# A change to a kernel

A Trainium2 kernel in Tile. Each change is traced through the code before it is run; then its result is given, and at the end why.

## The inputs

From the reference program:

~~~python
D_MODEL = 1024
BATCH = 1
SEQ = 512
DEPTH = 2
N_EVEN = (DEPTH + 1) // 2
N_ODD = DEPTH // 2
EPS = 1e-6
GLA_HEADS = 4
GLA_DK = 64
GLA_DV = 128
GLA_RANK = 16
GLA_TAU = 16.0
GLA_CHUNK = 64
GLA_QK = GLA_HEADS * GLA_DK
GLA_V = GLA_HEADS * GLA_DV
SWA_HEADS = 8
SWA_KV_HEADS = 2
SWA_HEAD_DIM = 64
SWA_GROUP = SWA_HEADS // SWA_KV_HEADS
WINDOW = 128
SWA_BLOCK = 128
SWA_Q = SWA_HEADS * SWA_HEAD_DIM
SWA_KV = SWA_KV_HEADS * SWA_HEAD_DIM
N_BUCKETS = 32
MAX_DISTANCE = 128
IN_SPLITS = (GLA_QK, GLA_QK, GLA_V, GLA_V, GLA_RANK, SWA_Q, SWA_KV, SWA_KV)
IN_COLS = GLA_QK + GLA_QK + GLA_V + GLA_V + GLA_RANK + SWA_Q + SWA_KV + SWA_KV
MIX_OUT = GLA_V + SWA_Q
POOL_WINDOWS = (2, 4, 8, 16)
POOL_GROUP = D_MODEL // 4
D_FF = 4 * D_MODEL
kernel_name = "hybrid_gla_swa_pool_adaln"
_drawn_inputs = setup_inputs
def setup_inputs(seed: int = 0) -> dict:
    key = jax.random.key(seed)
    ks = jax.random.split(key, 17)
    f32 = jnp.float32
    nrm = lambda k, s: jax.random.normal(k, s, f32)
    return {
        "x": nrm(ks[0], (BATCH, SEQ, D_MODEL)),
        "c": nrm(ks[1], (BATCH, D_MODEL)),
        "norm_w": 1.0 + 0.05 * nrm(ks[2], (DEPTH, 2, D_MODEL)),
        "ada_w": nrm(ks[3], (DEPTH, 2, D_MODEL, 3 * D_MODEL)) * (0.5 * D_MODEL ** -0.5),
        "ada_b": 0.01 * nrm(ks[4], (DEPTH, 2, 3 * D_MODEL)),
        "attn_w_in": nrm(ks[5], (N_EVEN, D_MODEL, IN_COLS)) * D_MODEL ** -0.5,
        "gla_w_gate": nrm(ks[6], (N_EVEN, GLA_RANK, GLA_QK)) * GLA_RANK ** -0.5,
        "gla_b_gate": 0.1 * nrm(ks[7], (N_EVEN, GLA_QK)),
        "gla_norm_w": 1.0 + 0.05 * nrm(ks[8], (N_EVEN, GLA_DV)),
        "attn_sinks": 0.5 * nrm(ks[9], (N_EVEN, SWA_HEADS)),
        "attn_w_out": nrm(ks[10], (N_EVEN, MIX_OUT, D_MODEL)) * MIX_OUT ** -0.5,
        "rel_bias": 0.5 * nrm(ks[11], (N_BUCKETS, SWA_HEADS)),
        "pool_w": nrm(ks[12], (N_ODD, 4, POOL_GROUP, POOL_GROUP)) * POOL_GROUP ** -0.5,
        "pool_scale": 1.0 + 0.1 * nrm(ks[13], (N_ODD, D_MODEL)),
        "mlp_w1": nrm(ks[14], (DEPTH, D_MODEL, D_FF)) * D_MODEL ** -0.5,
        "mlp_w2": nrm(ks[15], (DEPTH, D_FF, D_MODEL)) * D_FF ** -0.5,
        "final_norm_w": 1.0 + 0.05 * nrm(ks[16], (D_MODEL,)),
    }
def setup_inputs(seed=0):
    import zlib
    import numpy as np
    out = dict(_drawn_inputs(seed))
    spreads = {}
    factors = {'gla_b_gate': 7.136,
     'gla_norm_w': 7.063,
     'attn_sinks': 8.0,
     'rel_bias': 2.931,
     'pool_scale': 3.237}
    for name, (base, spread) in spreads.items():
        noise = np.random.default_rng([zlib.crc32(name.encode()), seed]).standard_normal(out[name].shape)
        drawn = base * np.exp(spread * noise) if base else spread * noise
        out[name] = __import__('jax').numpy.asarray(drawn.astype(out[name].dtype))
    for name, factor in factors.items():
        out[name] = (out[name] * factor).astype(out[name].dtype)
    return out
~~~

## The kernel

This version passes the check below. Parts that the changes do not touch are left out, as marked.

~~~python
import math
from contextlib import ExitStack
import numpy as np
import concourse.bass as bass
import concourse.tile as tile
from concourse import mybir
from concourse.masks import make_identity
from concourse._compat import with_exitstack
F32 = mybir.dt.float32
F32R = mybir.dt.float32r
I32 = mybir.dt.int32
AF = mybir.ActivationFunctionType
ALU = mybir.AluOpType
AX = mybir.AxisListType
P = 128
T = 512
D = 1024
ND = D // P
NT = T // P
FF = 4096
FC = 512
NFC = FF // FC
EPS = 1e-6
LR = 384
RAW = 1024
HALF = T // 2
PAD = 16
# ... lines 28 to 43 left out
def _bands():
    bands = np.zeros((P, 4, HALF), np.float32)
    starts = np.zeros((P, 4, PAD), np.float32)
    for g in range(4):
        w = 2 << g
        for s in range(P):
            bands[s, g, s : s + w] = 1.0 / w
            bands[s, g, s] -= 1.0
            for t in range(s, w - 1):
                starts[s, g, t] = 1.0 / (t + 1) - 1.0 / w
    return bands, starts
class _InOrder:
    def __init__(self, tc, engine):
        self.tc, self.engine = tc, engine
    def __getattr__(self, name):
        f = getattr(self.engine, name)
        return lambda *args, **kw: self.tc.keep_in_program_order(f(*args, **kw))
@with_exitstack
def trunk(ctx: ExitStack, tc: tile.TileContext, ins, out):
    nc = tc.nc
    V, S, G, TE = nc.vector, nc.scalar, nc.gpsimd, nc.tensor
    PSUM = bass.MemoryType.PSUM
    const = ctx.enter_context(tc.tile_pool(name="const", bufs=1))
    xpool = ctx.enter_context(tc.tile_pool(name="xpool", bufs=1))
    h_a = ctx.enter_context(tc.tile_pool(name="h_a", bufs=1))
    wraw = ctx.enter_context(tc.tile_pool(name="wraw", bufs=4))
    wsplit = ctx.enter_context(tc.tile_pool(name="wsplit", bufs=4))
    work = ctx.enter_context(tc.tile_pool(name="work", bufs=2))
    ps_mm = ctx.enter_context(tc.tile_pool(name="ps_mm", bufs=3, space=PSUM))
    ps_sc = ctx.enter_context(tc.tile_pool(name="ps_sc", bufs=2, space=PSUM))
    ps_tp = ctx.enter_context(tc.tile_pool(name="ps_tp", bufs=1, space=PSUM))
    ps_po = ctx.enter_context(tc.tile_pool(name="ps_po", bufs=1, space=PSUM))
    ps_ad = ctx.enter_context(tc.tile_pool(name="ps_ad", bufs=1, space=PSUM))
    uid = [0]
    def nm(s):
        uid[0] += 1
        return f"{s}_{uid[0]}"
    def mm_ps():
        return ps_mm.tile([P, 512], F32, tag="mm", name=nm("mm"))
    def sc_ps():
        return ps_sc.tile([P, 512], F32, tag="sc", name=nm("sc"))
    def tp_ps():
        return ps_tp.tile([P, 512], F32, tag="tp", name=nm("tp"))
    def po_ps():
        return ps_po.tile([P, 512], F32, tag="po", name=nm("po"))
    def ad_ps():
        return ps_ad.tile([P, 512], F32, tag="ad", name=nm("ad"))
    def wk(tag, shape, dt=F32, bufs=None):
        kw = {} if bufs is None else {"bufs": bufs}
        return work.tile(list(shape), dt, tag=tag, name=nm(tag), **kw)
    HALVES = (slice(0, HALF), slice(HALF, T))
    Q = _InOrder(tc, nc.sync)
    c_sb = const.tile([P, ND], F32, name="c_sb")
    Q.dma_start(c_sb, ins["c"][0].rearrange("(p k) -> p k", p=P))
    first = ExitStack()
    fpool = first.enter_context(tc.tile_pool(name="first", bufs=1))
    big = lambda name: fpool.tile([P, D], F32, tag="big", name=nm(name), bufs=14)
    wv00 = ins["ada_w"][0, 0].rearrange("(p k) n -> p k n", p=P)
    def ada_loads(j0, nj):
        w = nj * P
        kt_ = 1024 // (2 * w)
        tiles = []
        for k0 in range(0, ND, kt_):
            rv = big("adaw").rearrange("p (s k n) -> p s k n", s=2, k=kt_)
            for s in range(2):
                c0 = 1024 * s + j0 * P
                Q.dma_start(rv[:, s], wv00[:, k0 : k0 + kt_, c0 : c0 + w])
            tiles.append(rv)
        return tiles
# ... lines 113 to 116 left out
    ident = const.tile([P, P], F32, name="ident")
# ... lines 118 to 125 left out
    inv_d = const.tile([P, P], F32, name="inv_d")
    G.memset(inv_d, 1.0 / D)
    inv_v = const.tile([P, P], F32, name="inv_v")
    G.memset(inv_v, 1.0 / P)
    one_col = const.tile([P, 63], F32, name="one_col")
    G.memset(one_col, 0.0)
    G.memset(one_col[:, 31:32], 1.0)
    eps = const.tile([P, 1], F32, name="eps")
    G.memset(eps, EPS)
    S.preload_act_table_set("natural_log_exp_and_others")
    sc = const.tile([P, ND], F32, name="sc")
    ec = const.tile([P, ND], F32, name="ec")
    S.activation(ec, c_sb, AF.Exp, scale=-1.0)
    V.tensor_scalar(ec, ec, 1.0, None, op0=ALU.add)
    V.reciprocal(ec, ec)
    V.tensor_tensor(sc, c_sb, ec, op=ALU.mult)
    cols_b = const.tile([P, 96], F32, name="cols_b")
    cols_n = const.tile([P, 32], F32, name="cols_n")
    tp = tp_ps()[:, 0:P]
    TE.transpose(tp, rows_b, ident)
    S.copy(cols_b, tp[:, 0:96])
    V.tensor_scalar(cols_n, tp[:, 96:P], -0.5, None, op0=ALU.mult)
    cols_v = const.tile([P, 11], F32, name="cols_v")
    tp = po_ps()
    TE.transpose(tp[:, 0:11], rows_v, ident[0:11, 0:11])
    S.copy(cols_v, tp[:, 0:11])
    V.tensor_scalar(cols_v[:, 8:9], cols_v[:, 8:9], -0.5, None, op0=ALU.mult)
    gnw = cols_v[:, 8:9]
    bgate = lambda j: cols_v[:, 9 + j : 10 + j]
    x = [xpool.tile([P, T], F32, name=f"x{j}") for j in range(ND)]
    sqsum = {}
    def add_square(j, hf, n_, fast=False):
        new, xj = (lambda: wk("acc", (P, T))[:, 0:HALF]) if fast else (lambda: wk("sq", (P, HALF))), x[j][:, HALVES[hf]]
        if n_ == 0:
            sqsum[hf] = [wk("sqsum", (P, HALF))]
        elif n_ == 1 and fast:
            sqsum[hf].append(pp.tile([P, HALF], F32, tag="sqsum2", name=nm("sqsum2")))
        i = n_ % len(sqsum[hf])
        if n_ < len(sqsum[hf]) and (n_ == 0 or fast):
            S.activation(sqsum[hf][i], xj, AF.Square)
        else:
            sq = new()
            S.activation(sq, xj, AF.Square)
            e = V if i == 1 or n_ == ND - 1 else G
            e.tensor_tensor(sqsum[hf][i], sqsum[hf][i], sq, op=ALU.add)
        if n_ == ND - 1 and fast:
            V.tensor_tensor(sqsum[hf][0], sqsum[hf][0], sqsum[hf][1], op=ALU.add)
    def rsqrt2(ms, y0, u):
        S.activation(y0, ms, AF.Ln, bias=eps)
        S.activation(y0, y0, AF.Exp, scale=-0.5)
        S.activation(u, y0, AF.Square)
        V.scalar_tensor_tensor(u, ms, EPS, u, op0=ALU.add, op1=ALU.mult)
        V.scalar_tensor_tensor(u, u, 3.0, y0, op0=ALU.subtract, op1=ALU.mult)
        return u
    def rstd(hf, cols=HALF):
        ps = ad_ps()[:, 0:cols]
        if cols == HALF:
            TE.matmul(ps, inv_d, sqsum[hf][0], start=True, stop=True)
        else:
            for b in range(cols):
                TE.matmul(ps[:, b : b + 1], sqsum[hf][0][:, b * P : (b + 1) * P], inv_d[:, 0:1], start=True, stop=True)
        return rsqrt2(ps, wk("rs_y", (P, HALF))[:, 0:cols], wk("rs_u", (P, HALF))[:, 0:cols])
    mods = {}
    for l in range(2):
        for s in range(2):
            mods[l, s] = (const.tile([P, 24], F32, name=f"mod{l}{s}"), const.tile([P, ND], F32, name=f"amul{l}{s}"))
    ada_rows = const.tile([P, P], F32, name="ada_rows")
    G.memset(ada_rows, 0.0)
    def ada_sum(accs, m_view, b_view, n):
        ada_bias(ada_cross(accs, n), m_view, b_view)
    def ada_bias(ps, m_view, b_view):
        if len(m_view.shape) == 3:
            ps = ps.rearrange("p (s j) -> p s j", s=2)
        V.tensor_tensor(m_view, ps, b_view, op=ALU.add)
    def ada_cross(accs, n):
        ps = ad_ps()[:, 0:n]
        for j in range(n):
            for i, acc in enumerate(accs):
                TE.matmul(ps[:, j : j + 1], acc(j), one_col[:, 31:32], start=i == 0, stop=i == len(accs) - 1)
        return ps
    def ada_acc(acc, rv, sk, first):
        if first:
            V.tensor_scalar(acc, rv, sk, None, op0=ALU.mult)
        else:
            V.scalar_tensor_tensor(acc, rv, sk, acc, op0=ALU.mult, op1=ALU.add)
    def ada_cols(l, s, c0, share=1):
        mod, am = mods[l, s]
        acc = wk("acc", (P, T))
        wv = ins["ada_w"][l, s].rearrange("(p k) n -> p k n", p=P)
        for k0 in range(0, ND, 2):
            rt = wraw.tile([P, RAW], F32, tag="raw", name=nm("adaw"))
            rv = rt.rearrange("p (k n) -> p k n", k=2)
            nc.sync.dma_start(rv, wv[:, k0 : k0 + 2, c0 : c0 + 512])
            if k0 < ND - 2 * share:
                for k in range(2):
                    ada_acc(acc, rv[:, k], sc[:, k0 + k : k0 + k + 1], k0 + k == 0)
            else:
                for k in range(2):
                    S.mul(rv[:, k], rv[:, k], sc[:, k0 + k : k0 + k + 1])
                G.tensor_tensor(rv[:, 0], rv[:, 0], rv[:, 1], op=ALU.add)
                G.tensor_tensor(acc, acc, rv[:, 0], op=ALU.add)
        n_, o = c0 // 512, 8 * (2 * l + s)
        r = o + n_
        ps = ad_ps()[:, 0:P]
        for j in range(4):
            TE.matmul(ps[32 * j : 32 * j + 32], one_col[:, 31 - r : 63 - r], acc[:, j * P : (j + 1) * P],
                      start=True, stop=True)
        V.tensor_tensor(ada_rows, ada_rows, ps, op=ALU.add)
        if n_ == 5 or n_ == 3 and l == 0:
            n0 = 4 if l == 0 and n_ == 5 else 0
            ps = ad_ps()[:, 0 : 4 * (n_ + 1 - n0)]
            TE.matmul(ps, ada_rows, ident.rearrange("p (j c) -> p c j", c=32)[:, o + n0 : r + 1], start=True, stop=True)
            b0 = (l * 2 + s) * 24
            V.tensor_tensor(mod[:, 4 * n0 : 4 * n_ + 4], ps, cols_b[:, b0 + 4 * n0 : b0 + 4 * n_ + 4], op=ALU.add)
            if n0 == 0:
                b0 = (l * 2 + s) * 8
                V.scalar_tensor_tensor(am, mod[:, 8:16], 1.0, cols_n[:, b0 : b0 + 8], op0=ALU.add, op1=ALU.mult)
    def new_h(pool):
        return ([pool.tile([P, T], F32R, tag=f"hh{j}", name=nm("hh")) for j in range(ND)],
                [pool.tile([P, T], F32R, tag=f"hl{j}", name=nm("hl")) for j in range(ND)])
    def make_h(l, s, h, j, ts, rs, mix=False):
        mod, am = mods[l, s]
        t = wk("ht", (P, HALF))
        hj, lj, shift, scale = h[0][j][:, ts], h[1][j][:, ts], mod[:, j : j + 1], am[:, j : j + 1]
        if mix and j % 2:
            V.tensor_tensor(t, x[j][:, ts], rs, op=ALU.mult)
            S.activation(hj, t, AF.Identity, bias=shift, scale=scale)
            S.activation(t, t, AF.Identity, bias=shift, scale=scale)
            G.tensor_tensor(lj, t, hj.bitcast(F32), op=ALU.subtract)
        else:
            V.scalar_tensor_tensor(t, x[j][:, ts], scale, rs, op0=ALU.mult, op1=ALU.mult)
            S.activation(hj, t, AF.Identity, bias=shift)
            V.scalar_tensor_tensor(lj, t, shift, hj.bitcast(F32), op0=ALU.add, op1=ALU.subtract)
    spare = []
    turn = [0]
    def load_w(src, a, b, parts=1, lo=V):
        n = a * b
        rt = wraw.tile([P, RAW], F32, tag="raw", name=nm("w"))
        if parts == 1:
            nc.sync.dma_start(rt[:, :n].rearrange("p (a b) -> p a b", a=a), src)
        else:
            dst = rt[:, :n].rearrange("p (a c b) -> p a c b", a=a, c=parts)
            for i in range(parts):
                nc.sync.dma_start(dst[:, :, i], src[:, :, i])
        pool = wsplit
        if spare:
            turn[0] += 1
            if turn[0] % 6 >= 4:
                pool = spare[0]
        th = pool.tile([P, RAW], F32R, tag="wh", name=nm("wh"))
        tl = pool.tile([P, RAW], F32R, tag="wl", name=nm("wl"))
        S.copy(th[:, :n], rt[:, :n])
        lo.tensor_tensor(tl[:, :n], rt[:, :n], th[:, :n].bitcast(F32), op=ALU.subtract)
        return (
            th[:, :n].rearrange("p (a b) -> p a b", a=a),
            tl[:, :n].rearrange("p (a b) -> p a b", a=a),
        )
    def mm3(ps, wh, wl, ah, al, start, stop):
        TE.matmul(ps, wh, ah, start=start, stop=False)
        TE.matmul(ps, wh, al, start=False, stop=False)
        TE.matmul(ps, wl, ah, start=False, stop=stop)
    def x_update(j, ps, g, ts=slice(0, T)):
        V.scalar_tensor_tensor(x[j][:, ts], ps, g, x[j][:, ts], op0=ALU.mult, op1=ALU.add)
    def down_halves(tiles, ah, al, g, ks, between, squares=True):
        for hf, ts in enumerate(HALVES):
            for j in range(ND):
# ... lines 292 to 307 left out
    V, S, G, TE = [_InOrder(tc, e) for e in (V, S, G, TE)]
    def w_loads(j0, nj):
        tiles = []
        for j in range(j0, j0 + nj):
            rt = big("w")
            Q.dma_start(rt[:, 0:768], w_in[:, j, 1552:2320])
            tiles.append(rt)
        return tiles
    def w_hi(raws):
        his = []
        for rt in raws:
            th = wsplit.tile([P, RAW], F32R, tag="wh", name=nm("wh"))
            S.copy(th[:, 0:768], rt[:, 0:768])
            his.append(th)
        return his
    def w_lo(raws, his):
        los = []
        for rt, th in zip(raws, his):
            tl = wsplit.tile([P, RAW], F32R, tag="wl", name=nm("wl"))
            G.tensor_tensor(tl[:, 0:768], rt[:, 0:768], th[:, 0:768].bitcast(F32), op=ALU.subtract)
            los.append(tl)
        return los
    def ada_on_dve(rvs, ks, acc, first):
        kt_ = ND // len(rvs)
        for k in ks:
            ada_acc(acc, rvs[k // kt_][:, :, k % kt_], sc[:, k : k + 1], first and k == ks[0])
    def ada_on_act(rvs, acc):
        for k in range(2):
            S.mul(rvs[0][:, :, k], rvs[0][:, :, k], sc[:, k : k + 1])
        G.tensor_tensor(acc, rvs[0][:, :, 0], rvs[0][:, :, 1], op=ALU.add)
    def ada_psum(nj, acc):
        return ada_cross([lambda j: acc[:, j // nj, j % nj * P : (j % nj + 1) * P]], 2 * nj)
    def ada_mod(j0, nj, ps):
        some = lambda t: t.rearrange("p (s j) -> p s j", s=2)[:, :, j0 : j0 + nj]
        ada_bias(ps, some(mod00[:, 0:16]), some(cols_b[:, 0:16]))
        js = slice(j0, j0 + nj)
        V.scalar_tensor_tensor(am00[:, js], mod00[:, 8 + j0 : 8 + j0 + nj], 1.0, cols_n[:, js],
                               op0=ALU.add, op1=ALU.mult)
    new_acc = lambda nj: wk("acc", (P, T))[:, : 2 * nj * P].rearrange("p (s n) -> p s n", s=2)
    acc = new_acc(1)
    ada_on_dve(ada_first, range(ND), acc, True)
    ss = fpool.tile([P, NT], F32, name="ss")
    sy = fpool.tile([P, NT], F32, name="sy")
# ... lines 351 to 353 left out
    def x_in(tb, js):
        for j in js:
            TE.transpose(tps[j][:, tb * P : (tb + 1) * P], xin[tb][:, j * P : (j + 1) * P], ident)
    def rs_bcast(tb):
        TE.matmul(rs00[:, tb * P : (tb + 1) * P], ss[:, tb : tb + 1].broadcast_to([P, P]), ident, start=True, stop=True)
    def x_copy(j, e):
        e(x[j], tps[j])
    def rms_of(t0, t1, between=None):
        s_, y_ = ss[:, t0:t1], sy[:, t0:t1]
        V.tensor_scalar(s_, s_, 1.0 / D, EPS, op0=ALU.mult, op1=ALU.add)
        S.activation(y_, s_, AF.Ln)
        S.activation(y_, y_, AF.Exp, scale=-0.5)
        if between:
            between()
        V.tensor_tensor(s_, s_, y_, op=ALU.mult)
        V.tensor_tensor(s_, s_, y_, op=ALU.mult)
        V.scalar_tensor_tensor(s_, s_, 3.0, y_, op0=ALU.subtract, op1=ALU.mult)
# ... lines 371 to 374 left out
        S.activation(sqx, xin[tb], AF.Square, accum_out=ss[:, tb : tb + 1])
# ... lines 376 to 384 left out
    def x_scaled(j):
        xr[j] = fpool.tile([P, T], F32, tag="xr", name=nm("xr"), bufs=4)
        V.tensor_tensor(xr[j], x[j], rs00, op=ALU.mult)
    def h_parts(j):
        S.activation(hh[j], xr[j], AF.Identity, bias=mod00[:, j : j + 1], scale=am00[:, j : j + 1])
        S.activation(xr[j], xr[j], AF.Identity, bias=mod00[:, j : j + 1], scale=am00[:, j : j + 1])
    def h_lo(j):
        G.tensor_tensor(hl[j], xr[j], hh[j].bitcast(F32), op=ALU.subtract)
# ... lines 393 to 395 left out
    def load_stage(i):
        if 0 < i < n:
            loads[i] = ada_loads(*stages[i])
        if i < n:
            raws[i] = w_loads(*stages[i])
    def qkv(i, k_):
        j0, nj = stages[i]
        his, los = parts[i]
        for j in range(j0, j0 + nj):
            w, a = ((his, hh), (los, hh), (his, hl))[k_]
            for c in range(6):
                TE.matmul(qkv_ps[c], w[j - j0][:, c * P : (c + 1) * P], a[j], start=j == 0 and k_ == 0,
                          stop=j == ND - 1 and k_ == 2)
# ... lines 409 to 413 left out
    def split_w(i):
        his = w_hi(raws[i])
        parts[i] = (his, w_lo(raws[i], his))
    def x_late(j):
        tps.append(ad_ps())
        for tb in range(NT):
            x_in(tb, (j,))
        x_copy(j, V.tensor_copy)
    split_w(0)
    x_copy(2, S.copy)
    for i, (j0, nj) in enumerate(stages):
# ... lines 425 to 427 left out
        if more:
            n0, nn = stages[i + 1]
            rvs = loads[i + 1]
            acc, acc2 = new_acc(nn), fpool.tile([P, T], F32, tag="acc2", name=nm("acc2"), bufs=2)
# ... lines 432 to 461 left out
    V, S, G, TE = nc.vector, nc.scalar, nc.gpsimd, nc.tensor
    first.close()
    with ExitStack() as st:
        gp_ = st.enter_context(tc.tile_pool(name="gla", bufs=1))
        gw = st.enter_context(tc.tile_pool(name="gla_w", bufs=2))
        swa_stack = ExitStack()
        sp = swa_stack.enter_context(tc.tile_pool(name="swa", bufs=1, side="right"))
        sw = swa_stack.enter_context(tc.tile_pool(name="swa_w", bufs=2, side="right"))
        relb = sp.tile([33, 8], F32, name="relb")
        V.memset(relb, -1e30)
        G.dma_start(relb[0:32], ins["rel_bias"])
        buck = sw.tile([P, T], F32, tag="pT", name="buck")[0:33, 0:LR]
        G.dma_start(buck, ins["bucket_rows"])
        sink_in = sp.tile([P, 8], F32, name="sink_in")
        G.dma_start(sink_in, ins["attn_sinks"][0].partition_broadcast(P))
        sink = sp.tile([P, 8], F32, name="sink")
# ... lines 478 to 480 left out
        wgate = gp_.tile([16, 256], F32, name="wgate")
        G.dma_start(wgate, ins["gla_w_gate"][0])
        caus = gp_.tile([P, 2, P], F32, name="caus")
        G.memset(caus, 1.0)
        G.affine_select(out=caus, in_=caus, compare_op=ALU.is_ge, fill=0.0, base=0,
                        pattern=[[0, 2], [1, P]], channel_multiplier=-1)
# ... lines 487 to 489 left out
        rb = sw.tile([P, T], F32, tag="pT", name="rb")[0:8, 0:LR]
# ... lines 491 to 493 left out
        bias = [sp.tile([P, 4, 256], F32, name=f"bias{i}") for i in range(2)]
# ... lines 495 to 499 left out
        q2 = [sp.tile([P, T], F32R, name=f"q2_{i}") for i in range(8)]
        kh = [sp.tile([P, T], F32R, name=f"kh{i}") for i in range(2)]
        kl = [sp.tile([P, T], F32R, name=f"kl{i}") for i in range(2)]
# ... lines 503 to 516 left out
        vT = sw.tile([P, T], F32, tag="pT", name="vT")
# ... lines 518 to 521 left out
        sv = sp.tile([P, NT, P], F32, name="sv")
        V.tensor_copy(sv.rearrange("p a b -> p (a b)"), tp)
        osw = [gp_.tile([P, T], F32, name=f"osw{i}") for i in range(4)]
        def swa(n, kv):
# ... lines 526 to 529 left out
            s_sb = sw.tile([P, 4, 256], F32, tag="s", name=nm("s"))
# ... lines 531 to 538 left out
            m = sw.tile([P, 4], F32, tag="m", name=nm("m"))
            V.tensor_reduce(m, s_sb[:, :, lo:], axis=AX.X, op=ALU.max)
            V.tensor_tensor(m, m, sink[:, hs], op=ALU.max)
            es = sw.tile([P, 4], F32, tag="es", name=nm("es"))
            V.tensor_tensor(es, sink[:, hs], m, op=ALU.subtract)
            V.tensor_scalar(m, m, -1.0, None, op0=ALU.mult)
            den = sw.tile([P, 4], F32, tag="den", name=nm("den"))
# ... lines 546 to 555 left out
            for kb in kbs:
# ... lines 557 to 559 left out
                pT = sw.tile([P, T], F32, tag="pT", name=nm("pT"))
# ... lines 561 to 566 left out
        def proj(tiles, c0, m=P):
            ps = mm_ps()
            for k in range(ND):
                wh, wl, kk = tiles[k]
                mm3(ps[0:m], wh[:, kk, c0 : c0 + m], wl[:, kk, c0 : c0 + m], hh[k], hl[k], k == 0, k == ND - 1)
            return ps
        def load_cols(c0, n, per):
            by = []
            for k0 in range(0, ND, per):
                wh, wl = load_w(w_in[:, k0 : k0 + per, c0 : c0 + n], per, n, lo=G)
                by += [(wh, wl, i) for i in range(per)]
            return by
        def load_w_pair(i):
            by = []
            for k0 in (0, 4):
                src = w_in[:, k0 : k0 + 4, 0:512].rearrange("p k (b n) -> p k b n", b=2)
                wh, wl = load_w(src[:, :, :, i * P : (i + 1) * P], 4, 256, 2, lo=G)
                by += [(wh, wl, ii) for ii in range(4)]
            return by
        b_ = [gp_.tile([P, T], F32, name=f"b{i}") for i in range(2)]
        qt = [gp_.tile([P, T], F32, name=f"gq{i}") for i in range(2)]
        kt = [gp_.tile([P, T], F32, name=f"gk{i}") for i in range(2)]
        dec = [gp_.tile([P, 8], F32, name=f"dec{i}") for i in range(2)]
        kn = gp_.tile([P, NT, 256], F32, name="kn")
        gv = [gp_.tile([P, T], F32, name=f"gv{i}") for i in range(NT)]
        wt = {}
        def gates():
            t = load_cols(1536, 16, 8)
            glr = gw.tile([P, T], F32, tag="gm", name="glr")[0:16]
            S.copy(glr, proj(t, 0, 16)[0:16])
            wt["qk", 0] = load_w_pair(0)
            for i in range(2):
                ps = mm_ps()
                TE.matmul(ps, wgate[:, i * P : (i + 1) * P], glr, start=True, stop=True)
                e = gw.tile([P, T], F32, tag="ga", name=nm("ga"))
                S.activation(e, ps, AF.Abs, bias=bgate(i))
                mn = gw.tile([P, T], F32, tag="gm", name=nm("gm"))
# ... lines 604 to 610 left out
        def q_block(i):
            e = gw.tile([P, T], F32, tag="ga", name=nm("ge"))
            S.activation(e, b_[i], AF.Exp, scale=1.0 / 16)
            V.scalar_tensor_tensor(qt[i], proj(wt["qk", i], 0), 0.125, e, op0=ALU.mult, op1=ALU.mult)
            bl = b_[i].rearrange("p (n c) -> p n c", c=64)[:, :, 63:64]
            S.activation(dec[i], bl.rearrange("p n c -> p (n c)"), AF.Exp, scale=1.0 / 16)
        def k_block(i):
            e = gw.tile([P, T], F32, tag="gm", name=nm("ge"))
            S.activation(e, b_[i], AF.Exp, scale=-1.0 / 16)
            V.tensor_tensor(kt[i], proj(wt["qk", i], P), e, op=ALU.mult)
            if i == 0:
                wt["qk", 1] = load_w_pair(1)
        def k_end(i):
            e = gw.tile([P, T], F32, tag="ga", name=nm("ke"))
            V.tensor_tensor(e.rearrange("p (n c) -> p n c", c=64), kt[i].rearrange("p (n c) -> p n c", c=64),
                            dec[i].unsqueeze(2).broadcast_to([P, 8, 64]), op=ALU.mult)
            tp = mm_ps()
            for tb in range(NT):
                TE.transpose(tp[:, tb * P : (tb + 1) * P], e[:, tb * P : (tb + 1) * P], ident)
            S.copy(kn[:, :, i * P : (i + 1) * P], tp.rearrange("p (a b) -> p a b", a=NT))
# ... lines 631 to 668 left out
        h_b = ctx.enter_context(tc.tile_pool(name="h_b", bufs=1, side="right"))
        lp = late.enter_context(tc.tile_pool(name="late", bufs=1, side="right"))
        lw = late.enter_context(tc.tile_pool(name="late_w", bufs=2, side="right"))
        gg = lp.tile([P, 4, T], F32, name="gg")
        def gg_block(i):
            if i == 0:
                wt["g", 1] = load_cols(1280, 256, 4)
            S.activation(gg[:, i % 2 * 2 + i // 2], proj(wt["g", i // 2], i % 2 * P), AF.Silu)
        oh, ol = new_h(h_a)
        carry = [None]
        def gla_intra(tb):
            ts_ = slice(tb * P, (tb + 1) * P)
            aT = lw.tile([P, 4, P], F32, tag="aT", name=nm("aT"))
            G.memset(aT, 0.0)
            for o in range(2):
                ps = sc_ps().rearrange("p (h i) -> p h i", h=4)
                for i in range(2):
                    TE.matmul(ps[:, i], kt[i][rows2[o], ts_], qt[i][rows2[o], ts_], start=True, stop=True)
                V.copy_predicated(aT[:, 2 * o : 2 * o + 2], caus.bitcast(I32), ps[:, 0:2])
            return aT
        def gla_state(tb):
            state = carry[0]
            states = [state]
            for cc in range(2):
# ... lines 693 to 701 left out
                new = gw.tile([P, 256], F32, tag="state", name=nm("state"), bufs=4)
# ... lines 703 to 713 left out
        def gla_out(tb, aT, inter):
            ts_ = slice(tb * P, (tb + 1) * P)
            on = lw.tile([P, T], F32, tag="on", name=nm("on"))
            sq = gw.tile([P, T], F32, tag="ga", name=nm("osq"))
# ... lines 718 to 733 left out
            rs = rsqrt2(pm, gw.tile([P, T], F32, tag="gm", name=nm("gy")), gw.tile([P, T], F32, tag="ga", name=nm("gu")))
# ... lines 735 to 743 left out
        def swa_out(jp):
            wh, wl = load_w(w_out[:, 4:8, jp * 256 : jp * 256 + 256], 4, 256, lo=G)
            for j in (2 * jp, 2 * jp + 1):
                ps = mm_ps()
                cs = slice(j % 2 * P, (j % 2 + 1) * P)
                for i in range(4):
                    mm3(ps, wh[:, i, cs], wl[:, i, cs], oh[4 + i], ol[4 + i], i == 0, i == 3)
                x_update(j, ps, mod00[:, 16 + j : 17 + j])
# ... lines 752 to 768 left out
        def h_half(hf):
            rs = rstd(hf)
            for j in range(ND):
                make_h(0, 1, h, j, HALVES[hf], rs)
        down_halves(tiles, lambda i: oh[i], lambda i: ol[i], mod00[:, 16:24], 4, h_half)
        late.close()
    gp = ctx.enter_context(tc.tile_pool(name="mlp", bufs=2))
    spare.append(ctx.enter_context(tc.tile_pool(name="wsplit2", bufs=2)))
    class Mlp:
        def __init__(self, l, h):
            self.h, self.gate = h, mods[l, 1][0][:, 16:24]
            self.w1 = ins["mlp_w1"][l].rearrange("(k p) f -> p k f", p=P)
            self.w2 = ins["mlp_w2"][l].rearrange("(f p) d -> p f d", p=P)
        def new_g(self):
            return (gp.tile([P, 4, T], F32R, tag="gh", name=nm("gh")), gp.tile([P, 4, T], F32R, tag="gl", name=nm("gl")))
        def act(self, g, f, ts, ps):
            gh, gl = g
            r = gp.tile([P, T], F32, tag="r", name=nm("r"))[:, 0 : ts.stop - ts.start]
            S.activation(r, ps, AF.Relu)
            S.activation(gh[:, f, ts], r, AF.Square)
            V.tensor_tensor(r, r, r, op=ALU.mult)
            V.tensor_tensor(gl[:, f, ts], r, gh[:, f, ts].bitcast(F32), op=ALU.subtract)
        def load_first(self, lo):
            self.gs = [self.new_g(), self.new_g()]
            self.first = {(fp, k0): load_w(self.w1[:, k0 : k0 + 4, 256 * fp : 256 * fp + 256], 4, 256, lo=lo)
                          for fp in range(3) for k0 in (0, 4)}
        def up_part(self, ps, f, k, ts):
            (hh, hl), (wh, wl) = self.h, self.first[f // 2, k // 4 * 4]
            cs = slice(f % 2 * P, (f % 2 + 1) * P)
            mm3(ps, wh[:, k % 4, cs], wl[:, k % 4, cs], hh[k][:, ts], hl[k][:, ts], k == 0, k == ND - 1)
        def up_half(self, hf, wide, banks):
            ts = HALVES[hf]
            for fs in [range(wide)] + [[f] for f in range(wide, 6)]:
                pss = [banks()[:, 0:HALF] for f in fs]
                for k in range(ND):
                    for ps, f in zip(pss, fs):
                        self.up_part(ps, f, k, ts)
                for ps, f in zip(pss, fs):
                    self.act(self.gs[f // 4], f % 4, ts, ps)
        def up(self, c, g=None):
            hh, hl = self.h
            f0 = 2 if g else 0
            g = g or self.new_g()
            for f in range(f0, 4):
                if f % 2 == 0:
# ... lines 814 to 825 left out
        def down(self, c, g):
            gh, gl = g
            for j in range(ND):
                if j % 2 == 0:
                    wh, wl = load_w(self.w2[:, 4 * c : 4 * c + 4, j * P : j * P + 256], 4, 256)
                ps = mm_ps()
                cs = slice(j % 2 * P, (j % 2 + 1) * P)
                for f in range(4):
                    mm3(ps, wh[:, f, cs], wl[:, f, cs], gh[:, f], gl[:, f], f == 0, f == 3)
                x_update(j, ps, self.gate[:, j : j + 1])
        def middle(self, last, filler):
            gs = self.gs
            for c in range(1, NFC):
                g = self.up(c, gs[1] if c == 1 else None)
                if c > 1:
                    gs.append(g)
                if c - 1 < last:
                    self.down(c - 1, gs[c - 1])
                filler(c)
    def filler0(c):
        if c == 7:
            pool_load()
        if c <= 6:
            ada_cols(1, 0, 512 * (c - 1))
            ada_cols(1, 1, 512 * (c - 1))
    pool_stack = ExitStack()
    pp = pool_stack.enter_context(tc.tile_pool(name="poolm", bufs=1))
    gs = const.tile([P, ND], F32, name="gs")
    mod10, am10 = mods[1, 0]
    band_h = pp.tile([P, 4, HALF], F32R, name="band_h")
    first_h = pp.tile([P, 4, PAD], F32R, name="first_h")
    first_l = pp.tile([P, 4, PAD], F32R, name="first_l")
    shift_w = pp.tile([P, 4, 256], F32, name="shift_w")
    shift_h = pp.tile([P, ND], F32R, name="shift_h")
    shift_l = pp.tile([P, ND], F32R, name="shift_l")
    pw_h, pw_l, u_h, u_l, u_parts, u_ps = {}, {}, {}, {}, {}, {}
    four = [0]
    def bank4():
        four[0] += 1
        return (sc_ps, sc_ps, tp_ps, po_ps)[(four[0] - 1) % 4]()
    def h_tile(i, hi, name):
        return h_a.tile([P, T], F32R, tag=f"{'hh' if hi else 'hl'}{i}", name=nm(name))
    def pool_load():
        rt = wraw.tile([P, RAW], F32, tag="raw", name=nm("band"))
# ... lines 870 to 872 left out
        rt = wraw.tile([P, RAW], F32, tag="raw", name=nm("band"))
# ... lines 874 to 876 left out
        V.tensor_tensor(first_l, rv, first_h.bitcast(F32), op=ALU.subtract)
# ... lines 878 to 881 left out
        for g in range(4):
            if g % 2 == 0:
                rt = wraw.tile([P, RAW], F32, tag="raw", name=nm("pw"))
# ... lines 885 to 898 left out
    part = lambda lo, j: h1[lo][j][:, HALVES[1]]
    def pool_a(hf, j):
        V.scalar_tensor_tensor(part(1, j), x[j][:, HALVES[hf]], am10[:, j : j + 1], part(0, j).bitcast(F32),
                               op0=ALU.mult, op1=ALU.subtract)
    def pool_in(hf, g):
        ps = u_ps[hf, g] = bank4()
        for b in range(2):
            tb, o = slice(b * P, (b + 1) * P), ps[:, 256 * b : 256 * b + 256]
            for j in (2 * g, 2 * g + 1):
                a_h, a_l = part(0, j)[:, tb], part(1, j)[:, tb]
                TE.matmul(o, a_h, pw_h[j], start=j % 2 == 0, stop=False)
                TE.matmul(o, a_h, pw_l[j], start=False, stop=False)
                TE.matmul(o, a_l, pw_h[j], start=False, stop=j % 2 == 1)
    def pool_scale_u(hf, g):
        ps, rs = u_ps[hf, g], rs_u[hf]
        th, tl = h_tile(4 * hf + g, True, "uh"), h_tile(4 * hf + g, False, "ul")
        for b in range(2):
            o = ps[:, 256 * b : 256 * b + 256]
            V.scalar_tensor_tensor(o, o, rs[:, b : b + 1], shift_w[:, g], op0=ALU.mult, op1=ALU.add)
            u_h[2 * hf + b, g], u_l[2 * hf + b, g] = [t_[:, 256 * b : 256 * b + 256] for t_ in (th, tl)]
        S.copy(th, ps)
        u_parts[hf, g] = th, tl
    def pool_lo_u(hf, g):
        th, tl = u_parts[hf, g]
        V.tensor_tensor(tl, u_ps[hf, g], th.bitcast(F32), op=ALU.subtract)
    def pool_out(hf, n):
        g, b0 = n // 2, 2 * hf
        cs = slice(n % 2 * P, (n % 2 + 1) * P)
        ps = out_ps[hf, n] = bank4()[:, 0:HALF]
        mms = []
        for u in (u_h, u_l):
            mms.append((ps, u[b0, g][:, cs], band_h[:, g]))
        if hf:
            for u in (u_h, u_l):
                mms.append((ps[:, 0:PAD], u[b0 - 1, g][:, cs], band_h[:, g, P : P + PAD]))
        else:
            for u, r in ((u_h, first_h), (u_h, first_l), (u_l, first_h)):
                mms.append((ps[:, 0:PAD], u[0, g][:, cs], r[:, g]))
        for u in (u_h, u_l):
            mms.append((ps[:, P:HALF], u[b0 + 1, g][:, cs], band_h[:, g, 0:P]))
        for i, (o, lhs, rhs) in enumerate(mms):
            TE.matmul(o, lhs, rhs, start=i == 0, stop=i == len(mms) - 1)
    mlp0 = Mlp(0, h)
    mlp0.load_first(V)
    alternate = [0]
    def tp_po():
        alternate[0] += 1
        return (po_ps, tp_ps)[alternate[0] % 2]()
    for hf in range(2):
        mlp0.up_half(hf, 2, tp_po)
    mlp0.middle(6, filler0)
    h1 = new_h(h_b)
    mlp1 = Mlp(1, h1)
    out_ps, rs_u, rs_h, down_ps, up_ps, counts = {}, {}, {}, {}, {}, {}
    turn[0] = -1
    tiles, again = [[load_w(mlp0.w2[:, 24:32, j * P : (j + 1) * P], 8, P, lo=G) for j in js] for js in (range(ND), range(2))]
    mlp1.load_first(G)
    def nth(*key):
        counts[key] = counts.get(key, -1) + 1
        return counts[key]
    def s_down(hf, j, part):
        ts, (wh, wl) = HALVES[hf], (again if hf and j < 2 else tiles)[j]
        if part != "b":
            down_ps[hf, j] = mm_ps()[:, 0:HALF]
        for f in {"": range(8), "a": range(4), "b": range(4, 8)}[part]:
            gh, gl = mlp0.gs[6 + f // 4]
            mm3(down_ps[hf, j], wh[:, f], wl[:, f], gh[:, f % 4, ts], gl[:, f % 4, ts], f == 0, f == 7)
    def s_x(hf, j, _):
        x_update(j, down_ps[hf, j], mlp0.gate[:, j : j + 1], HALVES[hf])
        add_square(j, hf, nth("x", hf))
        S.mul(part(0, j), x[j][:, HALVES[hf]], am10[:, j : j + 1])
    def s_y(hf, n, _):
        x_update(n, out_ps[hf, n], gs[:, n : n + 1], HALVES[hf])
        add_square(n, hf, nth("y", hf), True)
    def s_r(hf, *_):
        rs_u[hf] = rstd(hf, 2)
    def s_R(hf, *_):
        rs_h[hf] = rstd(hf)
    def s_f(hf, f, part):
        if part != "b":
            up_ps[hf, f] = mm_ps()[:, 0:HALF]
        for k in {"": range(8), "a": range(4), "b": range(4, 8)}[part]:
            mlp1.up_part(up_ps[hf, f], f, k, HALVES[hf])
    steps = {
        "d": s_down, "x": s_x, "y": s_y, "r": s_r, "R": s_R, "f": s_f,
        "a": lambda hf, j, _: pool_a(hf, j),
        "u": lambda hf, g, _: pool_in(hf, g),
        "s": lambda hf, g, _: pool_scale_u(hf, g),
        "t": lambda hf, g, _: pool_lo_u(hf, g),
        "b": lambda hf, n, _: pool_out(hf, n),
        "h": lambda hf, j, _: make_h(1, 1, h1, j, HALVES[hf], rs_h[hf], True),
        "g": lambda hf, f, _: mlp1.act(mlp1.gs[f // 4], f % 4, HALVES[hf], up_ps[hf, f]),
    }
    E = mybir.EngineType
    with tc.manual_schedule(engines={E.PE, E.DVE, E.Activation}):
        for step in ("dA0 xA0 aA0 dA1 xA1 aA1 dA2 xA2 aA2 uA0 dA3 xA3 aA3 dA4 xA4 aA4 uA1 dA5 xA5 aA5 dA6 xA6 aA6 uA2 "
            "dA7 xA7 aA7 dB2 rA uA3 "
            "sA0 sA1 tA0 dB3 xB2 sA2 tA1 bA0 sA3 tA2 yA0 aB2 dB4a tA3 "
            "bA2 bA1 xB3 yA2 yA1 dB4b aB3 bA4 bA3 yA4 yA3 dB5a xB4 bA6 bA5 yA6 yA5 aB4 dB5b bA7 yA7 uB1 "
            "xB5 dB6 RA aB5 dB7 xB6 aB6 hA0 hA1 hA2 uB2 dB0 xB7 aB7 hA3 hA4 hA5 uB3 dB1 xB0 aB0 hA6 hA7 "
            "xB1 aB1 fA0 rB uB0 fA1 gA0 "
            "sB1 sB2 tB1 bB2 sB3 tB2 yB2 fA2a gA1 "
            "bB4 sB0 tB3 yB4 bB3 yB3 fA2b tB0 bB6 bB5 yB6 yB5 fA3a gA2 bB0 bB7 yB0 yB7 fA3b bB1 yB1 "
            "fA4 gA3 RB fA5 gA4 hB0 hB1 hB2 hB3 gA5 hB4 hB5 hB6 hB7 "
        ).split():
            steps[step[0]]("AB".index(step[1]), int(step[2:3] or 0), step[3:])
    pool_stack.close()
    mlp1.up_half(1, 3, mm_ps)
    fp = ctx.enter_context(tc.tile_pool(name="fin", bufs=2))
    fwb = fp.tile([P, D], F32, name="fwb", bufs=1)
    nc.sync.dma_start(fwb, ins["final_norm_w"].partition_broadcast(P))
    ss = fp.tile([P, 24], F32, name="ss", bufs=1)
    outs = {}
    def finish(hf, j):
        for tb in (2 * hf, 2 * hf + 1):
            if j % 4 == 0:
                outs[tb, j // 4] = sc_ps() if j < 4 else (tp_ps if tb % 2 else po_ps)()
            TE.transpose(outs[tb, j // 4][:, j % 4 * P : (j % 4 + 1) * P], x[j][:, tb * P : (tb + 1) * P], ident)
            if j in (3, 6, 7):
                c, c0, c1 = {3: (0, 0, 512), 6: (1, 0, 384), 7: (2, 384, 512)}[j]
                S.activation(wk("acc", (P, T))[:, c0:c1], outs[tb, j // 4][:, c0:c1], AF.Square,
                             accum_out=ss[:, 4 * tb + c : 4 * tb + c + 1])
            if j == ND - 1:
                r, y = ss[:, 16 + tb : 17 + tb], ss[:, 20 + tb : 21 + tb]
                V.reduce_sum(r, ss[:, 4 * tb : 4 * tb + 3], axis=AX.X)
                V.tensor_scalar(r, r, 1.0 / D, EPS, op0=ALU.mult, op1=ALU.add)
                S.activation(y, r, AF.Ln)
                S.activation(y, y, AF.Exp, scale=-0.5)
                V.scalar_tensor_tensor(r, r, y, y, op0=ALU.mult, op1=ALU.mult)
                V.tensor_scalar(r, r, -0.5, 1.5, op0=ALU.mult, op1=ALU.add)
                V.tensor_tensor(r, r, y, op=ALU.mult)
                o = wraw.tile([P, RAW], F32, tag="raw", name=nm("o"))
# ... lines 1031 to 1036 left out
    gh, gl = mlp1.gs[7]
    down_halves(tiles, lambda i: gh[:, i], lambda i: gl[:, i], mlp1.gate, 4, finish, False)
_INS = ["x", "c", "norm_w", "ada_w", "ada_b", "attn_w_in", "gla_w_gate", "gla_b_gate", "gla_norm_w",
        "attn_sinks", "attn_w_out", "rel_bias", "pool_w", "pool_scale", "mlp_w1", "mlp_w2", "final_norm_w"]
def kernel(**inputs):
# ... lines 1042 to 1048 left out
    for name, a in given.items():
        arrays[f"in_{name}"] = a
        aps[name] = nc.dram_tensor(f"in_{name}", a.shape, mybir.dt.from_np(a.dtype), kind="ExternalInput").ap()
    out = nc.dram_tensor("out_0", (1, T, D), F32, kind="ExternalOutput").ap()
# ... lines 1053 to 1057 left out
~~~

## The check

Each version is built for the chip and then run in the instruction-level simulator with its race detector on. The run must end, and the outputs must be finite and agree with the reference within bounds. A version can fail by a data race, a semaphore race, a deadlock, NaN or inf, wrong values, a read of memory that it has not written, or a refusal by the build. The simulator fills memory that was never written with NaN and refuses most reads of bytes that still belong to an earlier tile. Tile gives a tile its slot at its first write; tiles of one tag take their slots in the order in which the code first writes them, while other ready work may be reordered; a deadlock over slots is found when the kernel is built.

## Change 1, to the kernel above

~~~diff
--- before.py
+++ after.py
@@ -154,22 +154,26 @@
     bgate = lambda j: cols_v[:, 9 + j : 10 + j]
     x = [xpool.tile([P, T], F32, name=f"x{j}") for j in range(ND)]
     sqsum = {}
-    def add_square(j, hf, n_, fast=False):
-        new, xj = (lambda: wk("acc", (P, T))[:, 0:HALF]) if fast else (lambda: wk("sq", (P, HALF))), x[j][:, HALVES[hf]]
+    def add_square(j, hf, n_):
+        square(j, hf, n_)()
+    def square(j, hf, n_, fast=False):
+        xj, sums = x[j][:, HALVES[hf]], sqsum.get(hf)
         if n_ == 0:
-            sqsum[hf] = [wk("sqsum", (P, HALF))]
+            sums = sqsum[hf] = [wk("sqsum", (P, HALF))]
         elif n_ == 1 and fast:
-            sqsum[hf].append(pp.tile([P, HALF], F32, tag="sqsum2", name=nm("sqsum2")))
-        i = n_ % len(sqsum[hf])
-        if n_ < len(sqsum[hf]) and (n_ == 0 or fast):
-            S.activation(sqsum[hf][i], xj, AF.Square)
-        else:
-            sq = new()
-            S.activation(sq, xj, AF.Square)
+            sums.append(pp.tile([P, HALF], F32, tag="sqsum2", name=nm("sqsum2")))
+        i = n_ % len(sums)
+        if n_ == 0 or n_ == 1 and fast:
+            S.activation(sums[i], xj, AF.Square)
+            return lambda: None
+        sq = wk("acc", (P, T))[:, 0:HALF] if fast else wk("sq", (P, HALF))
+        S.activation(sq, xj, AF.Square)
+        def add():
             e = V if i == 1 or n_ == ND - 1 else G
-            e.tensor_tensor(sqsum[hf][i], sqsum[hf][i], sq, op=ALU.add)
-        if n_ == ND - 1 and fast:
-            V.tensor_tensor(sqsum[hf][0], sqsum[hf][0], sqsum[hf][1], op=ALU.add)
+            e.tensor_tensor(sums[i], sums[i], sq, op=ALU.add)
+            if n_ == ND - 1 and fast:
+                V.tensor_tensor(sums[0], sums[0], sums[1], op=ALU.add)
+        return add
     def rsqrt2(ms, y0, u):
         S.activation(y0, ms, AF.Ln, bias=eps)
         S.activation(y0, y0, AF.Exp, scale=-0.5)
@@ -244,18 +248,19 @@
         return ([pool.tile([P, T], F32R, tag=f"hh{j}", name=nm("hh")) for j in range(ND)],
                 [pool.tile([P, T], F32R, tag=f"hl{j}", name=nm("hl")) for j in range(ND)])
     def make_h(l, s, h, j, ts, rs, mix=False):
+        split_h(l, s, h, j, ts, rs, mix)()
+    def split_h(l, s, h, j, ts, rs, mix):
         mod, am = mods[l, s]
         t = wk("ht", (P, HALF))
         hj, lj, shift, scale = h[0][j][:, ts], h[1][j][:, ts], mod[:, j : j + 1], am[:, j : j + 1]
-        if mix and j % 2:
+        if mix:
             V.tensor_tensor(t, x[j][:, ts], rs, op=ALU.mult)
             S.activation(hj, t, AF.Identity, bias=shift, scale=scale)
             S.activation(t, t, AF.Identity, bias=shift, scale=scale)
-            G.tensor_tensor(lj, t, hj.bitcast(F32), op=ALU.subtract)
-        else:
-            V.scalar_tensor_tensor(t, x[j][:, ts], scale, rs, op0=ALU.mult, op1=ALU.mult)
-            S.activation(hj, t, AF.Identity, bias=shift)
-            V.scalar_tensor_tensor(lj, t, shift, hj.bitcast(F32), op0=ALU.add, op1=ALU.subtract)
+            return lambda: G.tensor_tensor(lj, t, hj.bitcast(F32), op=ALU.subtract)
+        V.scalar_tensor_tensor(t, x[j][:, ts], scale, rs, op0=ALU.mult, op1=ALU.mult)
+        S.activation(hj, t, AF.Identity, bias=shift)
+        return lambda: V.scalar_tensor_tensor(lj, t, shift, hj.bitcast(F32), op0=ALU.add, op1=ALU.subtract)
     spare = []
     turn = [0]
     def load_w(src, a, b, parts=1, lo=V):
@@ -782,12 +787,16 @@
         def new_g(self):
             return (gp.tile([P, 4, T], F32R, tag="gh", name=nm("gh")), gp.tile([P, 4, T], F32R, tag="gl", name=nm("gl")))
         def act(self, g, f, ts, ps):
+            self.act_parts(g, f, ts, ps)()
+        def act_parts(self, g, f, ts, ps):
             gh, gl = g
             r = gp.tile([P, T], F32, tag="r", name=nm("r"))[:, 0 : ts.stop - ts.start]
             S.activation(r, ps, AF.Relu)
             S.activation(gh[:, f, ts], r, AF.Square)
-            V.tensor_tensor(r, r, r, op=ALU.mult)
-            V.tensor_tensor(gl[:, f, ts], r, gh[:, f, ts].bitcast(F32), op=ALU.subtract)
+            def lo():
+                V.tensor_tensor(r, r, r, op=ALU.mult)
+                V.tensor_tensor(gl[:, f, ts], r, gh[:, f, ts].bitcast(F32), op=ALU.subtract)
+            return lo
         def load_first(self, lo):
             self.gs = [self.new_g(), self.new_g()]
             self.first = {(fp, k0): load_w(self.w1[:, k0 : k0 + 4, 256 * fp : 256 * fp + 256], 4, 256, lo=lo)
@@ -949,10 +958,11 @@
     mlp0.middle(6, filler0)
     h1 = new_h(h_b)
     mlp1 = Mlp(1, h1)
-    out_ps, rs_u, rs_h, down_ps, up_ps, counts = {}, {}, {}, {}, {}, {}
+    out_ps, rs_u, rs_h, down_ps, up_ps, counts, adds, h_los, g_los = [{} for i in range(9)]
     turn[0] = -1
     tiles, again = [[load_w(mlp0.w2[:, 24:32, j * P : (j + 1) * P], 8, P, lo=G) for j in js] for js in (range(ND), range(2))]
     mlp1.load_first(G)
+    PIECES = {"": range(8), "a": range(4), "b": range(4, 8), "c": range(6), "d": range(6, 8)}
     def nth(*key):
         counts[key] = counts.get(key, -1) + 1
         return counts[key]
@@ -960,16 +970,17 @@
         ts, (wh, wl) = HALVES[hf], (again if hf and j < 2 else tiles)[j]
         if part != "b":
             down_ps[hf, j] = mm_ps()[:, 0:HALF]
-        for f in {"": range(8), "a": range(4), "b": range(4, 8)}[part]:
+        for f in PIECES[part]:
             gh, gl = mlp0.gs[6 + f // 4]
             mm3(down_ps[hf, j], wh[:, f], wl[:, f], gh[:, f % 4, ts], gl[:, f % 4, ts], f == 0, f == 7)
     def s_x(hf, j, _):
         x_update(j, down_ps[hf, j], mlp0.gate[:, j : j + 1], HALVES[hf])
-        add_square(j, hf, nth("x", hf))
+    def s_X(hf, j, _):
+        adds[hf, j] = square(j, hf, nth("x", hf))
         S.mul(part(0, j), x[j][:, HALVES[hf]], am10[:, j : j + 1])
     def s_y(hf, n, _):
         x_update(n, out_ps[hf, n], gs[:, n : n + 1], HALVES[hf])
-        add_square(n, hf, nth("y", hf), True)
+        adds[hf, n] = square(n, hf, nth("y", hf), True)
     def s_r(hf, *_):
         rs_u[hf] = rstd(hf, 2)
     def s_R(hf, *_):
@@ -977,29 +988,35 @@
     def s_f(hf, f, part):
         if part != "b":
             up_ps[hf, f] = mm_ps()[:, 0:HALF]
-        for k in {"": range(8), "a": range(4), "b": range(4, 8)}[part]:
+        for k in PIECES[part]:
             mlp1.up_part(up_ps[hf, f], f, k, HALVES[hf])
+    def s_h(hf, j, _):
+        h_los[hf, j] = split_h(1, 1, h1, j, HALVES[hf], rs_h[hf], False)
+    def s_g(hf, f, _):
+        g_los[hf, f] = mlp1.act_parts(mlp1.gs[f // 4], f % 4, HALVES[hf], up_ps[hf, f])
     steps = {
-        "d": s_down, "x": s_x, "y": s_y, "r": s_r, "R": s_R, "f": s_f,
+        "d": s_down, "x": s_x, "X": s_X, "y": s_y, "r": s_r, "R": s_R, "f": s_f,
         "a": lambda hf, j, _: pool_a(hf, j),
         "u": lambda hf, g, _: pool_in(hf, g),
         "s": lambda hf, g, _: pool_scale_u(hf, g),
         "t": lambda hf, g, _: pool_lo_u(hf, g),
         "b": lambda hf, n, _: pool_out(hf, n),
-        "h": lambda hf, j, _: make_h(1, 1, h1, j, HALVES[hf], rs_h[hf], True),
-        "g": lambda hf, f, _: mlp1.act(mlp1.gs[f // 4], f % 4, HALVES[hf], up_ps[hf, f]),
+        "q": lambda hf, j, _: adds[hf, j](),
+        "h": s_h,
+        "l": lambda hf, j, _: h_los[hf, j](),
+        "g": s_g,
+        "e": lambda hf, f, _: g_los[hf, f](),
     }
     E = mybir.EngineType
     with tc.manual_schedule(engines={E.PE, E.DVE, E.Activation}):
-        for step in ("dA0 xA0 aA0 dA1 xA1 aA1 dA2 xA2 aA2 uA0 dA3 xA3 aA3 dA4 xA4 aA4 uA1 dA5 xA5 aA5 dA6 xA6 aA6 uA2 "
-            "dA7 xA7 aA7 dB2 rA uA3 "
-            "sA0 sA1 tA0 dB3 xB2 sA2 tA1 bA0 sA3 tA2 yA0 aB2 dB4a tA3 "
-            "bA2 bA1 xB3 yA2 yA1 dB4b aB3 bA4 bA3 yA4 yA3 dB5a xB4 bA6 bA5 yA6 yA5 aB4 dB5b bA7 yA7 uB1 "
-            "xB5 dB6 RA aB5 dB7 xB6 aB6 hA0 hA1 hA2 uB2 dB0 xB7 aB7 hA3 hA4 hA5 uB3 dB1 xB0 aB0 hA6 hA7 "
-            "xB1 aB1 fA0 rB uB0 fA1 gA0 "
-            "sB1 sB2 tB1 bB2 sB3 tB2 yB2 fA2a gA1 "
-            "bB4 sB0 tB3 yB4 bB3 yB3 fA2b tB0 bB6 bB5 yB6 yB5 fA3a gA2 bB0 bB7 yB0 yB7 fA3b bB1 yB1 "
-            "fA4 gA3 RB fA5 gA4 hB0 hB1 hB2 hB3 gA5 hB4 hB5 hB6 hB7 "
+        for step in ("dA0 xA0 XA0 qA0 aA0 dA1 xA1 XA1 qA1 aA1 dA2 xA2 XA2 qA2 aA2 uA0 dA3 xA3 XA3 qA3 aA3 dA4 xA4 XA4 qA4 aA4 uA1 "
+            "dA5 xA5 XA5 qA5 aA5 dA6 xA6 XA6 qA6 aA6 uA2 dA7 xA7 XA7 qA7 aA7 dB2c rA dB2d xB2 uA3 "
+            "sA0 sA1 tA0 XB2 sA2 tA1 dB3 bA0 dB4a sA3 yA0 tA2 tA3 bA2 bA1 xB3 XB3 aB2 yA2 yA1 qB3 aB3 dB4b "
+            "bA4 yA4 bA3 yA3 qA1 qA4 dB5a xB4 XB4 bA6 yA6 qA3 aB4 qB4 bA5 yA5 qA6 dB5b qA5 xB5 XB5 bA7 yA7 uB1 aB5 qB5 qA7 "
+            "dB6a RA dB6b hA0 xB6 XB6 hA1 lA0 aB6 qB6 hA2 lA1 dB7 uB2 hA3 lA2 xB7 XB7 hA4 lA3 aB7 qB7 hA5 lA4 dB0 uB3 "
+            "hA6 lA5 xB0 XB0 hA7 lA6 aB0 qB0 lA7 dB1 xB1 XB1 qB1 aB1 "
+            "fA0c rB fA0d uB0 gA0 fA1 sB1 sB2 tB1 sB3 tB2 sB0 bB2 yB2 tB3 bB4 yB4 tB0 fA2a gA1 bB3 yB3 bB6 yB6 qB3 qB6 eA0 fA2b "
+            "bB5 yB5 bB0 yB0 qB5 qB0 eA1 fA3a bB7 yB7 bB1 yB1 qB7 qB1 fA3b gA2 fA4a RB fA4b eA2 gA3 eA3 fA5 hB0 hB1 lB0 hB2 lB1 hB3 lB2 gA4 hB4 lB3 hB5 lB4 eA4 hB6 lB5 gA5 hB7 lB6 eA5 lB7 "
         ).split():
             steps[step[0]]("AB".index(step[1]), int(step[2:3] or 0), step[3:])
     pool_stack.close()
~~~

### Trace

1. The diff in order.
 - `add_square` becomes `square`, which returns a deferred add; it touches tags `sq`, `acc`, `sqsum`, `sqsum2`.
 - `make_h` becomes `split_h`, returning the low-part subtraction; tag `ht`.
 - `Mlp.act` becomes `act_parts`, returning the two V operations on `r`; tag `r`, tiles `gh`/`gl`.
 - Nine dictionaries are unpacked and `PIECES` is added, with keys "", "a", "b", "c" = 0..5 and "d" = 6..7.
 - `s_down` and `s_f` loop over `PIECES[part]`; they touch PSUM tag `mm` (three banks).
 - `s_x` is split into `s_x` and `s_X`; `s_h`, `s_g` and steps `q`, `l`, `e` are new.
 - The order string is rewritten.

2. Do the deferred adds hit the right sums? `sums` is bound when `square` runs, and `sqsum[hf] = [...]` at n_ = 0 makes a new list, so an add keeps its own list. The key `adds[hf, j]` serves both the x and the y phase. For B, X runs 2,3,4,5,6,7,0,1 and each of 3..1 gets its `q` before the matching `yB`; B2 is n_ = 0 and returns a no-op. For A's y phase the order is 0,2,1,4,3,6,5,7 with `q` for 1,4,3,6,5,7; 0 and 2 need none. B's y phase is 2,4,3,6,5,0,7,1 with `q` for 3,6,5,0,7,1. `qA7` (x) precedes `rA`, `qA7` (y) precedes `RA`, x's `qB1` precedes `rB`, and y's `qB1` precedes `RB`. No sum is lost.

3. Can tag `acc` (two slots) deadlock? A's y tiles in order: A1, A4, A3, A6, A5, A7. `yA3` needs the slot of A1 or of A4, and `qA1` and `qA4` are both written after `yA3`. A1 is n_ = 2, so i = 0 and `e` is G, an engine outside `manual_schedule`; its add needs only A1's square and `sums[0]`, so it can go first. `yA6` can take the slot of A1 or A4 that A3 left: `qA1` is on G, `qA4` is on V, and both are written before `yA6`. `yA5` can take A3's (`qA3`, G, earlier), and `yA7` can take A6's (`qA6`, V, earlier). B's tiles go in pairs with both `q` steps before the next pair. The suspicion closes.

4. Tags `ht` and `r`, two slots each. `hA0 hA1 lA0 hA2 lA1`: the third `ht` comes after `lA0` released the first; the last trip `hA7` follows `lA5`. `hB0 hB1 lB0 hB2` is alike. For `r`: `gA0`, `gA1`, `eA0`, `eA1`, `gA2`, `eA2`, `gA3`, `eA3`, `gA4`, `eA4`, `gA5`, `eA5`; never more than two are live. `sqsum`'s order is xA, xB, yA, yB: `XB2` comes before `yA0`, and `rA` has read the first by then.

5. PSUM banks from `bank4`, cycling sc, sc, tp, po. Numbers 0..3 are uA0..uA3; 4..11 are bA0, bA2, bA1, bA4, bA3, bA6, bA5, bA7; 12..15 are uB1, uB2, uB3, uB0; then bB2, bB4, bB3, bB6, bB5, bB0, bB7, bB1. bA1 (6) takes uA2's tp bank, and `tA2` stands before it. bA4 (7) takes uA3's, after `tA3`. uB1 (12) takes bA3's, after `yA3`. bB6 (19) takes uB0's, after `tB0`. bB1 (23) takes bB6's, after `yB6`. Each release stands earlier.

6. Shared halves `part(0, j)`. `XB2` overwrites what `uA1` read, and `uA1` is earlier. Each `aB` follows its `XB`: `XB3 aB2 ... aB3`, `XB4 ... aB4`, `XB5 ... aB5`. `uB1` follows `aB2` and `aB3`; `uB2` follows `aB4` and `aB5`; `uB3` follows `aB7`; `uB0` follows `aB1`. `hB` writes the same half only after all `uB`. Closed.

7. Split accumulations. The lines are:
 `if part != "b":` / `down_ps[hf, j] = mm_ps()[:, 0:HALF]` / `for f in PIECES[part]:`.
 The guard is a context line, unchanged. The old string used only parts "", "a" and "b", so "b" was the sole continuation. The new string has `dB2c rA dB2d`, `dB6a RA dB6b`, `fA0c rB fA0d`. Is "d" treated as a continuation?
 - `dB2c`: part "c" is not "b", so a tile M1 is taken; f = 0..5 run, 18 matmuls, the first with `start=True`.
 - `dB2d`: part "d" is not "b" either. `down_ps[1, 2]` is rebound to a second tile M2, which is a new tile of tag `mm`. f = 6 and 7 run with `start=f == 0`, which is False, so no matmul into M2 ever starts a group.
 - `xB2` reads `down_ps[1, 2]`, that is M2. M1 with f = 0..5 is read by nobody.

8. What does M2 hold? Tag `mm` has three banks; the preceding tiles are dA6, dA7 and M1, so M2 takes the bank that dA6 leaves after `xA6`. dA6's matmuls covered columns 0:256 on all 128 partitions, so the written bits there are set. The Trainium skill's PSUM page states that a matmul without `first_mm` accumulates where the bit is set and that VectorE reads clear nothing. So M2's first matmul adds onto dA6's finished sum: a read of bytes that belong to an earlier tile, through a tile that never wrote them. The stated check refuses such a read.

9. Even if that accumulate were let through, x[2] half B would get dA6 plus only f = 6..7, which is finite but wrong. Slots do not deadlock here: M1's last accessor is its own matmul, so it is released.

10. The same fault repeats in `s_f`: `fA0d` has part "d", takes a fresh `mm` tile, and k = 6, 7 run with `k == 0` False, after which `gA0` reads it. `dB6a`/`dB6b`, `fA2a`/`fA2b` and the other a/b pairs are sound, since "b" keeps the tile.

11. Other operands: `split_h` is called with mix False, so the subtraction is on V with SBUF operands; no G operation gains a PSUM operand. Nine names match `range(9)`. `ada_cols` and `down_halves` are partly left out; the finding does not rest on them.

12. Weighing. The deferred adds, `ht`, `r` and the banks close. The lost continuation at `dB2d` is certain on every schedule. Its first consequence is an accumulating matmul on a bank still holding dA6's data, met before any output is compared. The forecast is a refused read of another tile's bytes, with wrong values as the next most likely form if the accumulate is not counted as a read.

Verdict before the run: it reads memory that it has not written, or goes out of bounds (chance of passing: 3 in 100).

### Result

The version read memory that it had not written, or went out of bounds.

~~~text
RuntimeError: Attempt to read data for psum tensor mm_970_5738 (id: 261) accessed memory that's potentially conflicting with
  - mm_961_5634 (line 82, id: 256)
~~~

## Trying a fix

Steps 7 and 8 found this fault: counting `nm` calls makes `mm_970_5738` the second tile, taken by `dB2d`, and `mm_961_5634` that of `dA6`. A repair must keep the open tile for "d", also in `s_f` (step 10), where `fA0d` repeats the slip.

~~~diff
--- before.py
+++ after.py
@@ -969,5 +969,5 @@
     def s_down(hf, j, part):
         ts, (wh, wl) = HALVES[hf], (again if hf and j < 2 else tiles)[j]
-        if part != "b":
+        if part not in ("b", "d"):
             down_ps[hf, j] = mm_ps()[:, 0:HALF]
         for f in PIECES[part]:
@@ -987,5 +987,5 @@
         rs_h[hf] = rstd(hf)
     def s_f(hf, f, part):
-        if part != "b":
+        if part not in ("b", "d"):
             up_ps[hf, f] = mm_ps()[:, 0:HALF]
         for k in PIECES[part]:
~~~

Pieces "c" and "d" now form one group in one tile, so every `mm` tile has a starting matmul before it is read. With three banks, `dB3`, `dB4a`, `dB5a` and so on up to `fA5` each follow the reader of the tile three earlier. `rA` and `rB` use the separate `ad` bank. The remaining risk is the order around the deferred G add `qA1`, written after `yA3`, which a hidden scheduling fault could turn into a deadlock. Chance of passing: 88 in 100.

The patched version passed the check.

The run confirms that "c" and "d" share one tile at `dB2` and `fA0`, and that the order around the deferred `qA1` builds without deadlock; the patched version was not run on a chip. The patch cures the fault and takes back no part of the change. The two hunks were run together, so the `s_f` one is not proven alone, and no other test of `part` is printed.

## Why change 1 failed

The deciding rule is that a piece continuing a split accumulation must keep the tile its first piece took, since only that piece holds the matmul with `start` True. It comes from the lines `if part != "b":`, `f == 0` and `k == 0`. Before the change only "", "a" and "b" occurred, so the test sufficed.

A chip would be harmed too (not run): by the Trainium skill's PSUM page, a matmul without `first_mm` adds where the written bit is set. `xB2` would get `dA6`'s sum plus f = 6 and 7, and `dB2c`'s 18 matmuls would be lost.

The trace in hindsight. The forecast was right. Step 7 decided it by asking whether "d" counts as a continuation, and step 8 named the bank; both hold. Step 10's second place, `fA0d`, is the same fault in `s_f`, and the patched version mends it too. The open doubt in step 12, whether an accumulate counts as a read, bears only on the form of the failure: the run ended in the forecast refusal. The closings of steps 2 to 6 agree with the patched version, which passed with the same order string and deferred adds. Step 11 is wrong to call `ada_cols` partly left out, since it is printed whole; nothing rests on that. No deciding step rested on left-out lines.

To carry over. When a change adds new piece names to a split accumulation, check every test that decides whether a piece takes a new PSUM tile or continues the old one, and, for groups built like these, that nothing accumulates into a new tile before a matmul with `start` True has covered it.
